# Prompt index scoring in `select`: score chains of two items interleaved, causal bias folded into the first head, early quadrant products re-spaced

A Trainium2 kernel in raw Bass, reviewed for correctness before it was run.

## The reference

~~~python
import math
import jax
import jax.numpy as jnp
from jax import lax
import numpy as np
D_MODEL = 2048
BATCH = 1
SEQ = 1024
DEPTH = 1
DEC_BATCH = 8
DEC_SEQ = 4
PAST_LEN = 8192
PAGE_SIZE = 128
ML_H = 4
ML_W = D_MODEL // 2
ML_DH = ML_W // ML_H
SA_H = 4
SA_W = D_MODEL // 4
SA_DH = SA_W // SA_H
MEM_H = 4
MEM_W = D_MODEL // 4
MEM_DH = MEM_W // MEM_H
MIX_W = ML_W + SA_W + MEM_W
IDX_H = 8
IDX_D = 64
IDX_SCALE = (IDX_H * IDX_D) ** -0.5
TOPK_MAX = 256
N_MEM = 256
CHUNK = 64
Q_BLOCK = 128
ROPE_THETA = 10000.0
EPS = 1e-6
F32 = jnp.float32
IN_SPLITS = (
    ('ml_q', ML_W), ('ml_k', ML_W), ('ml_v', ML_W), ('ml_o', ML_W), ('ml_z', ML_W),
    ('ml_i', ML_H), ('ml_f', ML_H),
    ('sa_q', SA_W), ('sa_k', SA_W), ('sa_v', SA_W), ('sa_z', SA_W),
    ('idx_q', IDX_H * IDX_D), ('idx_k', IDX_D), ('idx_w', IDX_H),
    ('mem_q', MEM_W), ('mem_z', MEM_W),
)
IN_W = sum(w for _, w in IN_SPLITS)
kernel_name = 'hymba_mlstm_dsa_memory_decode_step'
def rmsnorm(x, g):
    xf = x.astype(F32)
    y = xf * lax.rsqrt(jnp.mean(xf * xf, axis=-1, keepdims=True) + EPS)
    return (y * g.astype(F32)).astype(x.dtype)
def rope(x, pos):
    half = x.shape[-1] // 2
    inv = ROPE_THETA ** (-jnp.arange(half, dtype=F32) / half)
    ang = pos.astype(F32)[:, None] * inv[None, :]
    cos = jnp.cos(ang)[None, :, None, :]
    sin = jnp.sin(ang)[None, :, None, :]
    x1 = x[..., :half].astype(F32)
    x2 = x[..., half:].astype(F32)
    return jnp.concatenate([x1 * cos - x2 * sin, x1 * sin + x2 * cos], axis=-1).astype(x.dtype)
def split_proj(h):
    out = {}
    off = 0
    for name, w in IN_SPLITS:
        out[name] = h[..., off:off + w]
        off += w
    return out
def mix_in(x, g_pre, w_in):
    return split_proj(rmsnorm(x, g_pre) @ w_in)
def mix_out(x, a, b, c, w_out, g_post):
    hcat = jnp.concatenate([a, b, c], axis=-1)
    return x + rmsnorm(hcat @ w_out, g_post)
def mlstm_chunkwise(q, k, v, ig, lf, C0, n0, m0):
    B, L, H, D = q.shape
    c = math.gcd(L, CHUNK)
    nc = L // c
    def to_chunks(a):
        a = a.reshape((B, nc, c) + a.shape[2:])
        a = jnp.moveaxis(a, 3, 2)
        return jnp.moveaxis(a, 1, 0)
    causal = jnp.tril(jnp.ones((c, c), dtype=bool))
    def step(carry, xs):
        C, n, m = carry
        qc, kc, vc, igc, lfc = xs
        b = jnp.cumsum(lfc, axis=-1)
        a = jnp.where(causal, b[..., :, None] - b[..., None, :] + igc[..., None, :], -jnp.inf)
        m_t = jnp.maximum(b + m[..., None], jnp.max(a, axis=-1))
        inter = jnp.exp(b + m[..., None] - m_t)
        dmat = jnp.exp(a - m_t[..., None])
        s = jnp.einsum('bhtd,bhsd->bhts', qc, kc) * dmat
        num = jnp.einsum('bhts,bhsv->bhtv', s, vc) + inter[..., None] * jnp.einsum('bhtk,bhkv->bhtv', qc, C)
        qn = jnp.sum(s, axis=-1) + inter * jnp.einsum('bhtk,bhk->bht', qc, n)
        h = num / jnp.maximum(jnp.abs(qn), jnp.exp(-m_t))[..., None]
        m_new = m_t[..., -1]
        w_end = jnp.exp(b[..., -1:] - b + igc - m_new[..., None])
        decay = jnp.exp(b[..., -1] + m - m_new)
        C_new = decay[..., None, None] * C + jnp.einsum('bhs,bhsk,bhsv->bhkv', w_end, kc, vc)
        n_new = decay[..., None] * n + jnp.einsum('bhs,bhsk->bhk', w_end, kc)
        return (C_new, n_new, m_new), h
    xs = (to_chunks(q), to_chunks(k), to_chunks(v), to_chunks(ig), to_chunks(lf))
    (C, n, m), hs = lax.scan(step, (C0, n0, m0), xs)
    h = jnp.swapaxes(jnp.moveaxis(hs, 0, 1), 2, 3).reshape(B, L, H, D)
    return h, C, n, m
def mlstm_branch(p, b_gates, g_head, C0, n0, m0, dtype):
    B, L, _ = p['ml_q'].shape
    shp = (B, L, ML_H, ML_DH)
    q = p['ml_q'].reshape(shp).astype(F32)
    k = p['ml_k'].reshape(shp).astype(F32) * (ML_DH ** -0.5)
    v = p['ml_v'].reshape(shp).astype(F32)
    bg = b_gates.astype(F32)
    ig = p['ml_i'].astype(F32) + bg[:ML_H]
    lf = jax.nn.log_sigmoid(p['ml_f'].astype(F32) + bg[ML_H:])
    h, C, n, m = mlstm_chunkwise(q, k, v, ig, lf, C0.astype(F32), n0.astype(F32), m0.astype(F32))
    h = h * lax.rsqrt(jnp.mean(h * h, axis=-1, keepdims=True) + EPS)
    h = h.reshape(B, L, ML_W) * g_head.astype(F32)
    out = h * jax.nn.sigmoid(p['ml_o'].astype(F32)) * jax.nn.silu(p['ml_z'].astype(F32))
    return out.astype(dtype), C, n, m
def dsa_project(p, pos):
    B, L, _ = p['sa_q'].shape
    shp = (B, L, SA_H, SA_DH)
    q = rope(p['sa_q'].reshape(shp), pos)
    k = rope(p['sa_k'].reshape(shp), pos)
    v = p['sa_v'].reshape(shp)
    qi = rope(p['idx_q'].reshape(B, L, IDX_H, IDX_D), pos)
    ki = rope(p['idx_k'][:, :, None, :], pos)[:, :, 0, :]
    return q, k, v, qi, p['idx_w'], ki
def select_keys(qi, wi, ki, valid, n_sel):
    dots = jnp.einsum('bqhd,bkd->bqhk', qi.astype(F32), ki.astype(F32))
    sc = jnp.einsum('bqh,bqhk->bqk', wi.astype(F32) * IDX_SCALE, jax.nn.relu(dots))
    sc = jnp.where(valid[None], sc, -jnp.inf)
    top, idx = lax.top_k(sc, n_sel)
    return idx, top > -jnp.inf
def attend_selected(q, ks, vs, ok):
    s = jnp.einsum('bqhd,bqnhd->bqhn', q.astype(F32), ks.astype(F32)) * (SA_DH ** -0.5)
    s = jnp.where(ok[:, :, None, :], s, -jnp.inf)
    a = jax.nn.softmax(s, axis=-1)
    return jnp.einsum('bqhn,bqnhd->bqhd', a, vs.astype(F32))
def gather_rows(a, idx):
    return jax.vmap(lambda ab, ib: ab[ib])(a, idx)
def dsa_prompt(p, dtype):
    B, L, _ = p['sa_q'].shape
    pos = jnp.arange(L, dtype=jnp.int32)
    q, k, v, qi, wi, ki = dsa_project(p, pos)
    n_sel = min(TOPK_MAX, L // 4)
    qb = math.gcd(L, Q_BLOCK)
    def block(s0):
        q_b = lax.dynamic_slice_in_dim(q, s0, qb, axis=1)
        qi_b = lax.dynamic_slice_in_dim(qi, s0, qb, axis=1)
        wi_b = lax.dynamic_slice_in_dim(wi, s0, qb, axis=1)
        valid = pos[None, :] <= (s0 + jnp.arange(qb, dtype=jnp.int32))[:, None]
        idx, ok = select_keys(qi_b, wi_b, ki, valid, n_sel)
        return attend_selected(q_b, gather_rows(k, idx), gather_rows(v, idx), ok)
    o = lax.map(block, jnp.arange(0, L, qb, dtype=jnp.int32))
    o = jnp.moveaxis(o, 0, 1).reshape(B, L, SA_W)
    out = o * jax.nn.silu(p['sa_z'].astype(F32))
    return out.astype(dtype), k, v, ki
def dsa_sample(p, cache_k, cache_v, cache_kidx, page_table, dtype):
    Bd, T, _ = p['sa_q'].shape
    P = page_table.shape[1] * PAGE_SIZE
    pos = P + jnp.arange(T, dtype=jnp.int32)
    q, k, v, qi, wi, ki = dsa_project(p, pos)
    ki_past = cache_kidx[page_table].reshape(Bd, P, IDX_D).astype(ki.dtype)
    ki_all = jnp.concatenate([ki_past, ki], axis=1)
    n_sel = min(TOPK_MAX, (P + T) // 4)
    valid = jnp.arange(P + T, dtype=jnp.int32)[None, :] <= pos[:, None]
    idx, ok = select_keys(qi, wi, ki_all, valid, n_sel)
    in_past = (idx < P)[..., None, None]
    pc = jnp.minimum(idx, P - 1)
    phys = jax.vmap(lambda pt, ib: pt[ib])(page_table, pc // PAGE_SIZE)
    slot = pc % PAGE_SIZE
    jn = jnp.clip(idx - P, 0, T - 1)
    ks = jnp.where(in_past, cache_k[phys, slot].astype(k.dtype), gather_rows(k, jn))
    vs = jnp.where(in_past, cache_v[phys, slot].astype(v.dtype), gather_rows(v, jn))
    o = attend_selected(q, ks, vs, ok).reshape(Bd, T, SA_W)
    out = o * jax.nn.silu(p['sa_z'].astype(F32))
    return out.astype(dtype), k, v, ki
def mem_kv(mem, g_mem, w_mem_k, w_mem_v):
    B, M, _ = mem.shape
    mn = rmsnorm(mem, g_mem)
    return (mn @ w_mem_k).reshape(B, M, MEM_H, MEM_DH), (mn @ w_mem_v).reshape(B, M, MEM_H, MEM_DH)
def mem_branch(p, mk, mv, dtype):
    B, L, _ = p['mem_q'].shape
    q = p['mem_q'].reshape(B, L, MEM_H, MEM_DH).astype(F32)
    s = jnp.einsum('blhd,bmhd->bhlm', q, mk.astype(F32)) * (MEM_DH ** -0.5)
    a = jax.nn.softmax(s, axis=-1)
    o = jnp.einsum('bhlm,bmhd->blhd', a, mv.astype(F32)).reshape(B, L, MEM_W)
    return (o * jax.nn.silu(p['mem_z'].astype(F32))).astype(dtype)
def layer(x_p, x_s, st_C, st_n, st_m, c_k, c_v, c_kidx, c_mk, c_mv, page_table, mem_prompt,
          g_pre, w_in, b_gates, g_head, w_mem_k, w_mem_v, g_mem, w_out, g_post):
    B = x_p.shape[0]
    pp = mix_in(x_p, g_pre, w_in)
    C0 = jnp.zeros((B, ML_H, ML_DH, ML_DH), F32)
    n0 = jnp.zeros((B, ML_H, ML_DH), F32)
    m0 = jnp.zeros((B, ML_H), F32)
    a_p, pC, pn, pm = mlstm_branch(pp, b_gates, g_head, C0, n0, m0, x_p.dtype)
    b_p, pk, pv, pki = dsa_prompt(pp, x_p.dtype)
    pmk, pmv = mem_kv(mem_prompt, g_mem, w_mem_k, w_mem_v)
    c_p = mem_branch(pp, pmk, pmv, x_p.dtype)
    y_p = mix_out(x_p, a_p, b_p, c_p, w_out, g_post)
    ps = mix_in(x_s, g_pre, w_in)
    a_s, sC, sn, sm = mlstm_branch(ps, b_gates, g_head, st_C, st_n, st_m, x_s.dtype)
    b_s, sk, sv, ski = dsa_sample(ps, c_k, c_v, c_kidx, page_table, x_s.dtype)
    c_s = mem_branch(ps, c_mk, c_mv, x_s.dtype)
    y_s = mix_out(x_s, a_s, b_s, c_s, w_out, g_post)
    return y_p, y_s, (pC, pn, pm, pk, pv, pki, pmk, pmv, sC, sn, sm, sk, sv, ski)
def setup_inputs(seed: int = 0) -> dict:
    key = jax.random.key(seed)
    ks = jax.random.split(key, 24)
    n_pages = PAST_LEN // PAGE_SIZE
    n_used = DEC_BATCH * n_pages
    n_pool = n_used + (n_used + 3) // 4
    def nrm(k, shape, s=1.0):
        return s * jax.random.normal(k, shape, F32)
    page_table = jax.random.permutation(ks[10], n_pool)[:n_used].reshape(DEC_BATCH, n_pages).astype(jnp.int32)
    b_gates = jnp.concatenate([nrm(ks[14], (DEPTH, ML_H), 0.1), 3.0 + nrm(ks[15], (DEPTH, ML_H), 0.5)], axis=-1)
    return {
        'x_prompt': nrm(ks[0], (BATCH, SEQ, D_MODEL)),
        'x_sample': nrm(ks[1], (DEC_BATCH, DEC_SEQ, D_MODEL)),
        'state_mlstm_C': nrm(ks[2], (DEPTH, DEC_BATCH, ML_H, ML_DH, ML_DH), 0.05),
        'state_mlstm_n': nrm(ks[3], (DEPTH, DEC_BATCH, ML_H, ML_DH), 0.5),
        'state_mlstm_m': nrm(ks[4], (DEPTH, DEC_BATCH, ML_H)),
        'cache_k': nrm(ks[5], (DEPTH, n_pool, PAGE_SIZE, SA_H, SA_DH)),
        'cache_v': nrm(ks[6], (DEPTH, n_pool, PAGE_SIZE, SA_H, SA_DH)),
        'cache_kidx': nrm(ks[7], (DEPTH, n_pool, PAGE_SIZE, IDX_D)),
        'cache_mem_k': nrm(ks[8], (DEPTH, DEC_BATCH, N_MEM, MEM_H, MEM_DH)),
        'cache_mem_v': nrm(ks[9], (DEPTH, DEC_BATCH, N_MEM, MEM_H, MEM_DH)),
        'page_table': page_table,
        'mem_prompt': nrm(ks[11], (BATCH, N_MEM, D_MODEL)),
        'g_pre': 1.0 + nrm(ks[12], (DEPTH, D_MODEL), 0.05),
        'w_in': nrm(ks[13], (DEPTH, D_MODEL, IN_W), D_MODEL ** -0.5),
        'b_gates': b_gates,
        'g_head': 1.0 + nrm(ks[16], (DEPTH, ML_W), 0.05),
        'w_mem_k': nrm(ks[17], (DEPTH, D_MODEL, MEM_W), D_MODEL ** -0.5),
        'w_mem_v': nrm(ks[18], (DEPTH, D_MODEL, MEM_W), D_MODEL ** -0.5),
        'g_mem': 1.0 + nrm(ks[19], (DEPTH, D_MODEL), 0.05),
        'w_out': nrm(ks[20], (DEPTH, MIX_W, D_MODEL), MIX_W ** -0.5),
        'g_post': 1.0 + nrm(ks[21], (DEPTH, D_MODEL), 0.05),
    }
def reference(x_prompt, x_sample, state_mlstm_C, state_mlstm_n, state_mlstm_m, cache_k, cache_v,
              cache_kidx, cache_mem_k, cache_mem_v, page_table, mem_prompt, g_pre, w_in, b_gates,
              g_head, w_mem_k, w_mem_v, g_mem, w_out, g_post):
    xp, xs = x_prompt, x_sample
    per_layer = []
    for l in range(DEPTH):
        xp, xs, new = layer(xp, xs, state_mlstm_C[l], state_mlstm_n[l], state_mlstm_m[l],
                            cache_k[l], cache_v[l], cache_kidx[l], cache_mem_k[l], cache_mem_v[l],
                            page_table, mem_prompt, g_pre[l], w_in[l], b_gates[l], g_head[l],
                            w_mem_k[l], w_mem_v[l], g_mem[l], w_out[l], g_post[l])
        per_layer.append(new)
    (p_C, p_n, p_m, p_k, p_v, p_kidx, p_mem_k, p_mem_v,
     s_C, s_n, s_m, s_k, s_v, s_kidx) = [jnp.stack(a) for a in zip(*per_layer)]
    return (xp, xs, p_C, p_n, p_m, p_k, p_v, p_kidx, p_mem_k, p_mem_v, s_C, s_n, s_m, s_k, s_v, s_kidx)
_drawn_inputs = setup_inputs
def setup_inputs(seed=0):
    import zlib
    import numpy as np
    out = dict(_drawn_inputs(seed))
    spreads = {}
    factors = {}
    for name, (base, spread) in spreads.items():
        noise = np.random.default_rng([zlib.crc32(name.encode()), seed]).standard_normal(out[name].shape)
        drawn = base * np.exp(spread * noise) if base else spread * noise
        out[name] = jnp.asarray(drawn.astype(out[name].dtype))
    for name, factor in factors.items():
        out[name] = (out[name] * factor).astype(out[name].dtype)
    return out
~~~

## The kernel before

This version passed the check below.

Parts that the change does not touch are left out, as marked.

~~~python
import math
from contextlib import ExitStack
import numpy as np
import concourse.bass as bass
from concourse import mybir
F32 = mybir.dt.float32
I32 = mybir.dt.int32
U32 = mybir.dt.uint32
BF16 = mybir.dt.bfloat16
ALU = mybir.AluOpType
ACT = mybir.ActivationFunctionType
AX = mybir.AxisListType.X
P = 128
D = 2048
KT = D // P
SEQ = 1024
DEC_B, DEC_T = 8, 4
NS = DEC_B * DEC_T
TOK = SEQ + NS
QT = SEQ // P
ML_H, ML_D = 4, 256
ML_W = ML_H * ML_D
CHUNK = P
NCH = SEQ // CHUNK
H, DH = 4, 128
HW = H * DH
IDX_H, IDX_D = 8, 64
IDX_SCALE = (IDX_H * IDX_D) ** -0.5
N_MEM = 256
TOPK = 256
PAGE, N_PAGES, N_POOL = 128, 64, 640
PAST = PAGE * N_PAGES
EPS = 1e-6
C_Q, C_K, C_V, C_O, C_Z = (ML_W * j for j in range(5))
C_I = 5 * ML_W
C_F = C_I + ML_H
C_SQ = C_F + ML_H
C_SK, C_SV, C_SZ, C_IQ = (C_SQ + HW * j for j in range(1, 5))
C_IK = C_IQ + IDX_H * IDX_D
C_IW = C_IK + IDX_D
C_MQ = C_IW + IDX_H
C_MZ = C_MQ + HW
IN_W = C_MZ + HW
T_Q, T_K, T_MQ, T_IQ, T_IK, T_SLOTS = 0, 4, 8, 12, 16, 17
NEG = -3.0e38
TAKEN = -3.3e38
# ... lines 47 to 69 left out
class Program:
# ... lines 71 to 74 left out
    def sem(self, name):
        s = self.stage.enter_context(self.nc.semaphore(name))
        self.in_stage.append(s)
        return s
    def queue_sems(self, name, n):
        return [self.outer.enter_context(self.nc.semaphore(f"{name}{j}")) for j in range(n)]
# ... lines 81 to 95 left out
    def sb(self, name, shape, dt=F32, at=None):
        return (at or self.outer).enter_context(self.nc.sbuf_tensor(name, shape, dt))
    def ps(self, name, shape, at, dt=F32):
        return at.enter_context(self.nc.psum_tensor(name, shape, dt))
    def scratch(self, name, shape, dt=F32):
        return self.nc.dram_tensor(name, shape, dt, kind="Internal").ap()
# ... lines 102 to 112 left out
N_TILES = QT + 1
P_BANKS = 6
class Gates:
    def __init__(self, k, st, wide):
        S = k.sem
        T = lambda name, shape: k.sb("gate_" + name, shape, F32, at=st)
# ... lines 119 to 205 left out
class FirstProjection:
    MEM_K, MEM_V = -1, -2
    BLOCKS = [[(C_IQ, 288), (C_I, 8)], [(MEM_K, HW)], [(C_IQ + 288, 296)], [(MEM_V, HW)]]
    N_B = len(BLOCKS)
    GATES, INDEX, LAST = 1, 2, 3
    PIECES = {0: (4, (0, 14016)), 1: (2, (2368, 6464)), 2: (2, (11648, 14016)), 3: (2, (0, 4096))}
# ... lines 212 to 250 left out
def project_index(k):
    nc, ins, outs = k.nc, k.ins, k.outs
    S = k.sem
# ... lines 254 to 266 left out
    ROWS = QT + 3
# ... lines 268 to 615 left out
S_COLS = PAST // 4 + DEC_T
MID = -3.15e38
S_COLS = PAST // 4 + DEC_T
MID = -3.15e38
class Quads:
    ORDER = [(C_SQ, ACT.Copy), (C_SK, ACT.Copy), (C_MQ, ACT.Copy), (C_SV, ACT.Copy), (C_Q, ACT.Copy), (C_Q + 512, ACT.Copy),
             (C_K, ACT.Copy), (C_K + 512, ACT.Copy), (C_V, ACT.Copy), (C_V + 512, ACT.Copy), (C_SZ, ACT.Silu),
             (C_MZ, ACT.Silu), (C_Z, ACT.Silu), (C_Z + 512, ACT.Silu), (C_O, ACT.Sigmoid), (C_O + 512, ACT.Sigmoid)]
    TURNED = [C_MQ, C_Q, C_Q + 512]
    N = len(ORDER)
# ... lines 626 to 643 left out
LIMITS_IN, MERGE_IN, START_IN, IDS_IN, ROTARY_IN, DOTS_IN = 4, 5, 7, 8, 9, 12
def select(k):
    nc, ins, outs = k.nc, k.ins, k.outs
    S = k.sem
# ... lines 648 to 651 left out
    unit_turned, dotted, relu_s, summed = S("unit_turned"), S("unit_dotted"), S("unit_relu"), S("unit_summed")
    qz_ready, s_copied = S("qz_wz_ready"), S("decode_scores_copied")
    ki_again, ki_in, q_in, q_free = S("kiT_loaded_again"), S("kiT_loaded"), k.sems("qiT_loaded", 2), S("qiT_free")
    dots, relus, accs, biased = S("dots_ready"), S("relu_ready"), S("score_summed"), S("score_biased")
    order_sem = S("select_dve_order")
    causal_ready, sel_ready, (sel_out,) = S("causal_ready"), S("selection_ready"), k.queue_sems("selection_stored", 1)
# ... lines 658 to 674 left out
    UNITS = 32
    NQ = fq.N
# ... lines 677 to 686 left out
    with ExitStack() as st:
# ... lines 688 to 700 left out
        ktT = pout[:, 0:4, :].rearrange("p (u a) (b c) -> p u (a b) c", u=2, c=P)
        kiT = pout[:, 4:6, :].rearrange("p a n -> p (a n)")
        qiT = spare[:, :].rearrange("p (u j n) -> p u j n", u=2, n=P)
        causal = spare[:, :].rearrange("p (t n) -> p t n", t=2)
        vals = k.sb("vals", [P, TOPK], at=st)
        cidx = k.sb("cidx", [P, TOPK], U32, at=st)
        qi4 = vals[:, :].rearrange("p (u j n) -> p u j n", u=2, n=NS)
        ktn = k.sb("ktn", [P, NS], at=st)
        rn = k.sb("rn", [P, 16], at=st)
        iw = k.sb("iw", [P, 6, IDX_H], at=st)
        pick = k.sb("pick_sb", [P, 2, 8], at=st)
        nbias = k.sb("nbias", [P, DEC_T], at=st)
        kpos = k.sb("kpos_sb", [P, 512], at=st)
        qrel = k.sb("qrel_sb", [P, 2 * QT], at=st)
        slot0 = k.sb("slot0_sb", [P, 1], at=st)
        code = k.sb("slot_code", [P, 1], at=st)
# ... lines 717 to 723 left out
        lists = ss[0:NS, 1024:2048].bitcast(I32).rearrange("t (g n) -> t g n", g=4)
        merged, shift = vals[0:NS, :].bitcast(I32), cidx[0:NS, :].bitcast(I32)
        i1, place, slot, page = (spare[:, 64 * j:64 * (j + 1)].bitcast(I32) for j in range(4))
        is_new = spare[:, 256:320]
# ... lines 728 to 730 left out
        qb, prod = (f2[:, 1024 * j:1024 * (j + 1)].rearrange("p (c n) -> p c n", c=2) for j in range(2))
        def chunk(m):
            if m < 2:
                return sc23[:, m, :]
# ... lines 735 to 749 left out
        quarter = [eighth(flat[:, at:at + 2048]) for at in (6144, 4096, 8192, 10240, 12288)]
        kiT_late = k.area[:, 6144:7168]
        relu_i = k.area[:, 4096:6144].rearrange("p (m n) -> p m n", n=512)
        rows_a, rows_b, rows_d = eighth(k.area[:, 0:4096]), eighth(flat[:, 0:4096]), eighth(k.area[:, 4096:8192])
        part2, part3, qout = (fourth(pout[:, 2 * j:2 * j + 2, :]) for j in range(3))
        qk = f1.rearrange("p (u h d) -> p u h d", u=2, d=DH)
        rqk = f2[:, 0:1024].rearrange("p (h d) -> p h d", d=DH)
        ta = f2[:, 1024:2048].rearrange("p (a h d) -> p a h d", a=2, d=DH // 2)
        cs = spare[:, 512:768].rearrange("p (u a d) -> p u a d", u=2, a=2)
        keep_at = ss[:, 0:1536].rearrange("p (s q) -> p s q", q=P)
        mq = ss[0:NS, 1536:2048]
        block = st.enter_context(nc.Block())
        def items():
            for j in range(2):
                yield j, 2 + j, j, 0, (3 + j) * P
            for tile in range(4, QT):
                for f in range(2):
                    yield 2 * tile - 6 + f, tile, tile % 2, f, min((tile + 1) * P - 512 * f, 512)
        EARLY = [m for m, _, _, _, n in items() if n >= 3 * P]
        lo_, hi_ = slice(0, SEQ // 2), slice(SEQ // 2, SEQ)
        a11, a12, a21, a22 = (k.xT[:, c:c + 8, r] for r in (lo_, hi_) for c in (0, 8))
        def product_at(n, t):
            return bank[t // 2 * 2][:, 256 * (t % 2):256 * (t % 2) + 256] if fq.turned(n) else bank[t][:, 0:256]
        def rotated_in(n):
            return range(3 * (n - ROTARY_IN), 3 * (n - ROTARY_IN) + 3) if 0 <= n - ROTARY_IN < 3 else ()
        def turned_before(n, phase):
            if phase in (3, 5) and rotated_in(n):
                return [rotated_in(n)[(phase - 3) // 2]]
            if phase == 1 and rotated_in(n - 1):
                return [rotated_in(n - 1)[2]]
            return []
        @block.sync
        def _(sp):
            sp.dma_start(pick[:, :, :], ins["pick"].rearrange("p (s c) -> p s c", s=2)).then_inc(pick_in, 16)
# ... lines 784 to 789 left out
            for s2 in range(2):
                sp.dma_start(kiT[64 * s2:64 * s2 + 64, :], k.headT[0:IDX_D, T_IK, 0:SEQ]).then_inc(ki_in, 16)
            for name, dst in (("new_bias", nbias), ("qrel", qrel), ("slot0", slot0), ("cand_base", cbase)):
                sp.dma_start(dst[:], ins[name][:, :]).then_inc(small, 16)
            sp.dma_start(kpos[:], ins["kpos"][0:1, :].partition_broadcast(P)).then_inc(small, 16)
            sp.dma_start(new0[:], ins["new_ids"][0:1, 0:2 * NS].partition_broadcast(P)).then_inc(small, 16)
            sp.dma_start(iw[:, :, :], k.proj[2 * P:SEQ, C_IW:C_MQ].rearrange("(i p) h -> p i h", p=P)
                         ).then_inc(small, 16)
            for tile, u in ((2, 0), (3, 1)):
                sp.dma_start(qiT[:, u, :, :], k.headT[:, T_IQ:T_IK, tile * P:(tile + 1) * P]).then_inc(q_in[u], 16)
            def load_quarter(n, name):
                j = fq.PLACES[n][name]
# ... lines 802 to 810 left out
            for s2 in range(2):
                sp.dma_start(kiT_late[64 * s2:64 * s2 + 64, :], k.headT[0:IDX_D, T_IK, 0:SEQ]).then_inc(ki_again, 16)
            for tile in range(4, QT):
                sp.wait_ge(q_free, tile - 3)
                sp.dma_start(qiT[:, tile % 2, :, :], k.headT[:, T_IQ:T_IK, tile * P:(tile + 1) * P]
                             ).then_inc(q_in[tile % 2], 16)
            def load_next(n, name):
                j = fq.PLACES[n][name]
                if n + 1 < NQ:
                    for x in ("11", "21", "12", "22"):
                        if fq.PLACES[n + 1][x] == j:
                            load_quarter(n + 1, x)
            def store_quad(n, kind, t):
                lower, right = kind in (1, 2), kind >= 2
                if kind == 0:
                    sp.wait_ge(first_read, 8 * n + 4 + t + 1)
                elif fq.shaped(n):
                    sp.wait_ge(shaped, 12 * fq.shaped_before(n) + 4 * (kind - 1) + t + 1)
                else:
                    sp.wait_ge(sums_read, 20 * n + 4 * (kind + 1) + t + 1)
                if fq.turned(n):
                    r0, j = 256 * (t % 2) + (SEQ // 2 if lower else 0), t // 2 + (2 if right else 0)
# ... lines 833 to 929 left out
        def _(pool):
# ... lines 931 to 947 left out
            def settle(g, r):
# ... lines 949 to 951 left out
                if r == 0:
                    order.step(nc.gpsimd.tensor_scalar(level[:, cs_], over[:, cs_], 0.0, -2147483648.0, ALU.is_gt, ALU.mult))
                    order.step(nc.gpsimd.tensor_scalar(side[:, cs_], over[:, cs_], 0.0, 2.0, ALU.is_gt, ALU.mult))
                    order.step(nc.gpsimd.tensor_scalar(side[:, cs_], side[:, cs_], -1.0, None, ALU.add))
                else:
                    order.step(nc.gpsimd.tensor_tensor(over[:, cs_], over[:, cs_], side[:, cs_], ALU.mult))
                    order.step(nc.gpsimd.tensor_scalar(kept[:, cs_], over[:, cs_], 0.0, float(1 << (31 - r)), ALU.is_gt,
                                                       ALU.mult))
                    order.step(nc.gpsimd.tensor_tensor(level[:, cs_], level[:, cs_], kept[:, cs_], ALU.add))
# ... lines 961 to 970 left out
            for g in range(4):
                part = slice(NS * g, NS * g + NS)
                nc.gpsimd.dma_start(k.cand[:, g, :], cidx[part, :].bitcast(I32)).then_inc(cand_out, 16)
                nc.gpsimd.dma_start(v2[:, TOPK * g:TOPK * (g + 1)], vals[part, :]).then_inc(vals_in, 16)
            pool.wait_ge(starts_ready, 4)
            pool.wait_ge(cand_out, 64)
# ... lines 977 to 1010 left out
        def _(pe):
            def turn(n):
# ... lines 1013 to 1025 left out
                if n % 8 == 7:
                    pe.wait_ge(unit_turned, 2 * n + 2)
                    pe.sem_inc(pages_turned, 1)
            def dot(n):
                p = n // 8
# ... lines 1031 to 1036 left out
                for b2 in range(2):
                    half = slice(64 * b2, 64 * b2 + 64)
                    last = nc.tensor.matmul(bank[6 + n % 2][half, :], qz[:, 2 * p + b2, half], ktT[:, n % 2, :, half],
                                            start=True, stop=True)
                last.then_inc(dotted, 1)
            def total(n):
# ... lines 1043 to 1060 left out
                for b2 in range(2):
                    b = 2 * p + b2
                    last = nc.tensor.matmul(bank[6][:, 4 * p:4 * p + 4], qz[:, b, :],
                                            ktn[:, DEC_T * b:DEC_T * (b + 1)], start=b2 == 0, stop=b2 == 1)
            last.then_inc(dotted, 1)
            pe.wait_ge(relu_s, UNITS + 1)
            for p in range(4):
                last = nc.tensor.matmul(bank[7][:, 0:4], wz[:, 2 * p, :], rn[:, 4 * p:4 * p + 4],
                                        start=p == 0, stop=p == 3)
            last.then_inc(summed, 1)
            def early(i):
                at0 = fq.PLACES[0]
                t, phase, half = i // 2 % 4, i // 8, i % 2
                name, c0 = ("11", "21")[phase], 8 * phase
                if i == 0:
                    pe.wait_ge(s_copied, 5)
                if t == 0 and half == 0:
                    pe.wait_ge(q_loaded[at0[name]], 16)
                if phase == 1 and half == 0:
                    pe.wait_ge(first_read, t + 1)
                for c in range(4 * half, 4 * half + 4):
                    last = nc.tensor.matmul(bank[t][:, 0:256], k.xT[:, c0 + c, t * P:(t + 1) * P], quarter[at0[name]][:, c, :],
                                            start=phase == 0 and c == 0, stop=c == 7, skip_group_check=True)
                if half:
                    last.then_inc(product, 1)
            pe.wait_ge(ki_in, 32)
            pe.wait_ge(kt_a, UNITS)
            pe.wait_ge(kt_v, UNITS)
            pe.sem_inc(relus, 4)
            for m, tile, u, f, n in items():
                if f == 0:
                    pe.wait_ge(q_in[u], 16 * (tile // 2))
                if m == EARLY[4]:
                    pe.wait_ge(ki_again, 32)
                for h in range(IDX_H):
                    half = slice(64 * (h % 2), 64 * (h % 2) + 64)
                    if m == 0 and h == 3:
                        pe.wait_ge(s_copied, 5)
                    pe.wait_ge(relus, m * 8 + h + 1)
                    last = nc.tensor.matmul(bank[4 + h % 4][:, 0:n], qiT[half, u, h // 2, :],
                                            (kiT if m < EARLY[4] else kiT_late)[half, 512 * f:512 * f + n], start=True,
                                            stop=True)
                    last.then_inc(dots, 1)
                    if m in EARLY and h % 4 == 3:
                        early(2 * EARLY.index(m) + h // 4)
                if f == 1 or tile < 4:
                    pe.wait_ge(dots, m * 8 + 8)
                    pe.sem_inc(q_free, 1)
            pe.wait_ge(relus, 84)
            at = None
            def quad_decode(n):
                for c in range(KT):
                    for j in range(4):
                        name = f"{1 + c // 8}{1 + j // 2}"
                        last = nc.tensor.matmul(bank[4][NS * j:NS * (j + 1), 0:P], k.xT[:, c, SEQ:TOK],
                                                at[name][:, c % 8, P * (j % 2):P * (j % 2 + 1)], start=c == 0,
                                                stop=c == KT - 1, skip_group_check=True)
                last.then_inc(decoded, 1)
            def turn_groups(q):
                r, place = rows(q)[1], 2 * q
                pe.wait_ge(sa_done, q + 1)
                groups = [[rqk[0:r, H * g + h, :] for h in range(H)] for g in range(2)]
                if q == QT:
                    pe.wait_ge(mq_in, 16)
                    groups.append([mq[0:r, h * DH:(h + 1) * DH] for h in range(H)])
                for g, heads in enumerate(groups):
                    if place + g >= 2:
                        pe.wait_ge(g_kept, place + g - 1)
                    for j, x in enumerate(heads):
                        last = nc.tensor.transpose(rbank[g % 2][:, j * P:j * P + r], x, k.ident[0:r, 0:r])
                    last.then_inc(g_turned, 1)
            def quad(n):
                nonlocal at
                at = {name: quarter[j] for name, j in fq.PLACES[n].items()}
                loaded = lambda name: pe.wait_ge(q_loaded[fq.PLACES[n][name]], 16 * fq.uses(n, name))
                upper, lower = 0, SEQ // 2
                of_x = lambda c0, r0: lambda c, a, b: k.xT[:, c0 + c, r0 + a:r0 + b]
                of = lambda x: lambda c, a, b: x[:, c, a:b]
                for phase, (x, name, first_) in enumerate((
                        (of_x(0, upper), "11", True), (of_x(8, upper), "21", False), (of(rows_b), "11", True),
                        (of_x(0, lower), "X", True), (of_x(8, lower), "21", False), (of(rows_a), "12", True),
                        (of(rows_d), "22", False))):
                    for q in turned_before(n, phase):
# ... lines 1144 to 1147 left out
                    for t in (1, 3) if whole else range(4):
# ... lines 1149 to 1176 left out
                                loaded(name_)
                            quad_decode(n)
                        for c in range(8):
                            if whole:
                                u = t // 2
                                last = nc.tensor.matmul(bank[2 * u][:, :], at[name][:, c, P * u:P * (u + 1)], x(c, 0, SEQ // 2),
                                                        start=first_ and c == 0, stop=c == 7, skip_group_check=True)
                            else:
                                last = nc.tensor.matmul(bank[t][:, 0:256], x(c, t * P, (t + 1) * P), at[name][:, c, :],
                                                        start=first_ and c == 0, stop=c == 7, skip_group_check=True)
                        last.then_inc(product, 2 if whole else 1)
            at = {name: quarter[j] for name, j in fq.PLACES[0].items()}
            for name in ("12", "22"):
                pe.wait_ge(q_loaded[fq.PLACES[0][name]], 16)
            quad_decode(0)
            for n in range(NQ):
                quad(n)
        @block.scalar
        def _(act):
            for n in range(UNITS):
                act.wait_ge(unit_turned, 2 * n + 1)
                if n >= 2:
                    act.wait_ge(dotted, n - 1)
                nc.scalar.activation(ktT[:, n % 2, 0:4, :].rearrange("p a b -> p (a b)"), bank[4][:, :],
                                     ACT.Copy).then_inc(kt_a, 1)
                if n:
                    act.wait_ge(dotted, n)
                    if n > 4:
                        act.wait_ge(summed, (n - 5) // 2 + 1)
                    nc.scalar.activation(relu[:, (n - 1) % 4, :], bank[6 + (n - 1) % 2][:, :],
                                         ACT.Relu).then_inc(relu_s, 1)
            n = UNITS
            act.wait_ge(dotted, n)
            act.wait_ge(summed, (n - 5) // 2 + 1)
            nc.scalar.activation(relu[:, (n - 1) % 4, :], bank[6 + (n - 1) % 2][:, :], ACT.Relu).then_inc(relu_s, 1)
            act.wait_ge(dotted, n + 1)
            nc.scalar.activation(rn[:], bank[6][:, 0:16], ACT.Relu).then_inc(relu_s, 1)
            act.wait_ge(summed, UNITS // 2)
            for m, tile, u, f, n in items():
                for h in range(IDX_H):
                    act.wait_ge(dots, m * 8 + h + 1)
                    act.wait_ge(accs, m * 8 + h + 1)
                    nc.scalar.activation(relu_i[:, h % 4, 0:n], bank[4 + h % 4][:, 0:n], ACT.Relu).then_inc(relus, 1)
                if m in EARLY:
                    kind, t = EARLY.index(m) // 4, EARLY.index(m) % 4
                    act.wait_ge(product, 4 * kind + t + 1)
                    nc.scalar.activation((part2, qout)[kind][:, t, :], product_at(0, t), ACT.Copy).then_inc(first_read, 1)
            def tally(g, r):
                if r:
                    act.wait_ge(bias_set[g], r)
                elif g == 0:
                    act.wait_ge(causal_out, 16 * 2)
                for x, j in enumerate(range(3 * g, 3 * g + 3)):
                    if x == 2:
                        act.wait_ge(counted[g], 3 * r + 1)
                    elif r or g:
                        act.wait_ge(counted[1 - g], 3 * (r + g - 1) + x + 2)
                    nc.scalar.activation(signs[j % 2][:, 0:widths[j]], spans[j], ACT.Sign,
                                         bias=bias[:, j:j + 1].bitcast(F32) if r else 0.0, scale=1.0,
                                         accum_out=count[:, j:j + 1]).then_inc(counted[g], 1)
# ... lines 1237 to 1241 left out
                place, at_ = 2 * q, slice(r0, r0 + r)
                if q:
                    act.wait_ge(r_stored, 16 * q)
                for g in range(3 if q == QT else 2):
                    act.wait_ge(g_turned, place + g + 1)
                    nc.scalar.activation(keep_at[:, 4 * g:4 * g + 4, 0:r],
                                         rbank[g % 2][:, :].rearrange("p (h q) -> p h q", q=P)[:, :, 0:r], ACT.Copy
                                         ).then_inc(g_kept, 1)
                top = T_IQ if q == QT else T_MQ
                act.wait_ge(g_kept, place + top // 4)
                act.dma_start(k.headT[:, 0:top, at_], keep_at[:, 0:top, 0:r]).then_inc(r_stored, 16)
            def quad(n):
                function = fq.function(n)
                for kind, out in enumerate((part2, qout)):
                    for t in range(4):
                        if n:
                            act.wait_ge(product, 28 * n + 4 * kind + t + 1)
                            if kind == 0:
                                act.wait_ge(sums_read, 20 * (n - 1) + 16 + t + 1)
                            else:
                                act.wait_ge(quad_out[t], 64 * n)
                            nc.scalar.activation(out[:, t, :], product_at(n, t), function if kind else ACT.Copy
                                                 ).then_inc(first_read, 1)
                        if kind == 0 and t == 3:
                            act.wait_ge(decoded, n + 1)
                            act.wait_ge(decode_out, 64 * n)
                            nc.scalar.activation(pout_dec[:, :], bank[4][:, 0:P], function).then_inc(decode_read, 1)
                        if n:
                            tallies(n, 4 * kind + t, 1)
                    if kind == 0:
                        for q in turned_before(n, 1):
                            keep_groups(q)
                tallies(n, 8 if n else 0, 16 if n else 24)
                if n == LIMITS_IN + 1:
                    for m, t, u, f, wd in items():
                        act.wait_ge(sel_ready, t - 1)
                        act.dma_start(k.sel[t * P:(t + 1) * P, 512 * f:512 * f + wd], chunk(m)[:, 0:wd]).then_inc(sel_out, 16)
                for q in turned_before(n, 3):
                    keep_groups(q)
                for kind in (2, 3, 4):
                    if kind == 3:
                        for q in turned_before(n, 5):
                            keep_groups(q)
                    for t in range(4) if fq.shaped(n) else ():
                        act.wait_ge(sums_read, 20 * n + 4 * kind + t + 1)
                        nc.scalar.activation(qout[:, t, :], qout[:, t, :], function).then_inc(shaped, 1)
            act.wait_ge(accs, 84)
            for n in range(NQ):
                quad(n)
            act.wait_ge(r_stored, 16 * N_TILES)
        @block.vector
        def _(dve):
# ... lines 1294 to 1321 left out
            order.then()
            dve.sem_inc(qz_ready, 1)
            dve.sem_inc(wz_ready, 1)
            for n in range(1, UNITS):
                keep_keys(n)
# ... lines 1327 to 1331 left out
            for j in range(4):
                nc.vector.tensor_copy(ss[:, 512 * j:512 * (j + 1)], bank[j][:, :]).then_inc(s_copied, 1)
            nc.vector.tensor_tensor(ss[:, S_COLS - DEC_T:], bank[7][:, 0:4], nbias[:], ALU.add).then_inc(s_copied, 1)
            order(nc.vector.tensor_scalar(iw[:], iw[:], IDX_SCALE, None, ALU.mult))
            order(nc.vector.tensor_scalar(code[:], slot0[:], 4096.0, None, ALU.mult))
            def early_sum(i):
                at0, part = fq.PLACES[0], slice(2 * (i % 4), 2 * (i % 4) + 2)
                if 0 <= i < 4:
                    dve.wait_ge(x_sums, i + 1)
                    nc.vector.tensor_tensor(rows_b[:, part, :], a22[:, part, :], a21[:, part, :], ALU.subtract
                                            ).then_inc(x_sums, 1)
                elif i == 5:
                    for name in ("12", "22"):
                        dve.wait_ge(q_loaded[at0[name]], 16)
                    nc.vector.tensor_tensor(quarter[at0["X"]], quarter[at0["22"]], quarter[at0["12"]], ALU.subtract
                                            ).then_inc(w_sums, 1)
            dve.sem_inc(accs, 4)
            for m, tile, u, f, n in items():
                dst = chunk(m)[:, 0:n]
                nc.vector.tensor_scalar(dst, kpos[:, 0:n], qrel[:, 2 * tile + f:2 * tile + f + 1], NEG, ALU.is_gt,
                                        ALU.mult).then_inc(biased, 1)
                dve.wait_ge(biased, m + 1)
                for h in range(IDX_H):
                    dve.wait_ge(relus, m * 8 + h + 5)
                    if h:
                        dve.wait_ge(accs, m * 8 + h + 4)
                    nc.vector.scalar_tensor_tensor(dst, relu_i[:, h % 4, 0:n], iw[:, tile - 2, h:h + 1], dst, ALU.mult,
                                                   ALU.add).then_inc(accs, 1)
                    if m in EARLY and h % 4 == 3:
                        early_sum(2 * EARLY.index(m) + h // 4 - 1)
            dve.wait_ge(accs, 84)
            def causal_tiles():
                for t in range(2):
                    nc.vector.tensor_scalar(causal[:, t, :], kpos[:], qrel[:, 2 * t:2 * t + 1], NEG, ALU.is_gt,
                                            ALU.mult).then_inc(causal_ready, 1)
            def candidates(i, what):
                if what == 0:
                    order.step(nc.vector.max(m8s[:], ss[:]))
                elif what == 1:
                    order(nc.vector.tensor_copy(vals[:, 8 * i:8 * i + 8], m8s[:]))
                    order.step(nc.vector.max_index(c8s[:], m8s[:], ss[:]))
                else:
                    order(nc.vector.tensor_copy(cidx[:, 8 * i:8 * i + 8], c8s[:]))
                    order.step(nc.vector.match_replace(out=ss[:], in_to_replace=m8s[:], in_values=ss[:], imm_value=TAKEN))
            def limits():
# ... lines 1377 to 1380 left out
            def above_low(j):
                at_ = scratch[:, 0:widths[j]]
                order.step(nc.vector.tensor_scalar(at_, spans[j], low[:, j:j + 1], None, ALU.is_gt))
                order.step(nc.vector.tensor_reduce(above[:, j:j + 1], at_, AX, ALU.add))
            def choose():
# ... lines 1386 to 1395 left out
            def mark(j):
# ... lines 1397 to 1400 left out
                order.step(nc.vector.scalar_tensor_tensor(eq, prefix[:, 0:n], left, eq, ALU.is_le, ALU.mult))
                order.step(nc.vector.scalar_tensor_tensor(eq, spans[j], cut[:, j:j + 1], eq, ALU.is_gt, ALU.add))
                nc.vector.tensor_scalar(spans[j], eq, -1.0, -NEG, ALU.add, ALU.mult).then_inc(sel_ready, 1)
            def merge(i):
                if i == 0:
# ... lines 1406 to 1418 left out
            def splice(g):
# ... lines 1420 to 1424 left out
                order.step(nc.vector.tensor_tensor(shift, lists[:, g, :], merged, ALU.subtract))
                nc.vector.scalar_tensor_tensor(shift, kpos[0:NS, 0:TOPK], first[:, g:g + 1], shift, ALU.is_ge,
                                               ALU.mult).then_inc(list_ready, 1)
                dve.wait_ge(list_ready, 2 * g)
# ... lines 1429 to 1439 left out
            def look_up(x, what):
                lo = slice(32 * x, 32 * x + 32)
                if what == 0:
                    order.step(nc.vector.tensor_tensor(hit, kpos[:, 0:N_PAGES].unsqueeze(1).to_broadcast([P, 32, N_PAGES]),
                                                       page[:, lo].unsqueeze(2).to_broadcast([P, 32, N_PAGES]), ALU.is_equal))
                elif what == 1:
                    if x == 0:
                        dve.wait_ge(table_in, 16)
# ... lines 1448 to 1452 left out
            def row_ids():
# ... lines 1454 to 1456 left out
                order.step(nc.vector.tensor_tensor(k.rids[:], slot[:], place[:], ALU.add))
                order(nc.vector.tensor_scalar(k.rbias[:], k.rids[:], float(N_POOL * PAGE), NEG, ALU.is_ge, ALU.mult))
                order(nc.vector.tensor_scalar(k.rowid[:], k.rids[:], float(N_POOL * PAGE - 1), None, ALU.min))
                order.then()
                dve.sem_inc(gc_ready, 1)
            rotary = Order(dve, sa_ord)
            def rotate(q, what):
# ... lines 1464 to 1470 left out
                else:
                    rotate_sums(nc.vector, rotary, r, rqk, ta, DH // 2)
                    dve.sem_inc(sa_done, 1)
            def key_dots(n):
                c, q = n % 4, n % 4 // 2
# ... lines 1476 to 1532 left out
            def quad(n):
# ... lines 1534 to 1551 left out
                for kind, (out, x) in enumerate(((part2, part2), (part3, part2), (qout, part2), (qout, part3), (qout, part2))):
                    for t in range(4):
                        dve.wait_ge(product, 28 * n + 4 * (kind + 2) + t + 1)
                        if kind == 1:
                            dve.wait_ge(sums_read, 20 * n + t + 1)
                        if kind >= 2:
                            dve.wait_ge(sums_read, 20 * n + 4 * (kind - 2 if kind == 3 else 0) + t + 1)
                            dve.wait_ge(quad_out[t], 16 * (4 * n + kind - 1))
                        nc.vector.tensor_tensor(out[:, t, :], x[:, t, :], product_at(n, t), ALU.add).then_inc(sums_read, 1)
                        choosing(n, 8 + 4 * kind + t)
            for n in range(NQ):
                quad(n)
SCALE = DH ** -0.5
O_W = 512
O_B = D // O_W
A_UNITS = QT * H
A_LAG = 6
def attend_bc(k):
    nc, ins, outs = k.nc, k.ins, k.outs
    S = k.sem
# ... lines 1572 to 1596 left out
    HT = KT // 2
    k.w_a = lambda b: k.area[:, HT * O_W * b:HT * O_W * (b + 1)].rearrange("p (c n) -> p c n", c=HT)
    QUADS = 16
    FIRST_QUAD = 6
    with ExitStack() as st:
        T = lambda name, shape, dt=F32: k.sb("at_" + name, shape, dt, at=st)
# ... lines 1603 to 1742 left out
        def _(pe):
# ... lines 1744 to 1804 left out
            def turn_p(s):
# ... lines 1806 to 1813 left out
                last.then_inc(p_turned, 1)
            def dots(s):
                t, h = s // H, s % H
                if h == 0:
# ... lines 1818 to 1997 left out
        def _(dve):
# ... lines 1999 to 2044 left out
            order.step(nc.vector.scalar_tensor_tensor(lt[:, TOPK:], nd[:], SCALE, nbias, ALU.mult, ALU.add))
            nc.vector.tensor_reduce(stat[:, 0:1], lt[:], AX, ALU.max, negate=True).then_inc(pd_max, 1)
            def set_spread(c, src, done):
                nc.vector.tensor_copy(spread[:, c, :, :].rearrange("p g (j x) -> p g j x", x=36)[:, :, :, 0:H],
# ... lines 2049 to 2079 left out
            def logits(s):
# ... lines 2081 to 2091 left out
                dve.sem_inc(read, 1)
                nc.vector.tensor_reduce(nm[:, u:u + 1], lg[:, 0:wd], AX, ALU.max, negate=True).then_inc(max_ready, 1)
            def finish(s):
                t, h, u = s // H, s % H, s % 2
# ... lines 2096 to 2136 left out
UNITS = NCH * ML_H
UNIT_WORDS = 4 * (4 * ML_D + V1 + 2 * P)
# ... lines 2139 to 2163 left out
LAG = 5
DEC = DEC_B * ML_H
def mix_out(k):
    nc, ins, outs = k.nc, k.ins, k.outs
    S = k.sem
# ... lines 2169 to 2201 left out
    HT = KT // 2
    LATE = 10
    K_SCALE = ML_D ** -0.5
    with ExitStack() as st:
        T = lambda name, shape: k.sb("mo_" + name, shape, F32, at=st)
# ... lines 2207 to 2672 left out
        def _(pe):
            def turn(n):
# ... lines 2675 to 2679 left out
                last.then_inc(turned, 1)
            def dots(n):
                pe.wait_ge(qk_kept, n + 1)
                if n >= 1:
# ... lines 2684 to 2834 left out
            pe.wait_ge(gq_in, 16 * 2 * O_B)
            nc.tensor.matmul(acc1[:, 0:1], same_row[:, :], ss[:, 0, 0:1], start=True, stop=True).then_inc(totalled, 1)
def build(nc, ins, outs):
    k = Program(nc, ins, outs)
# ... lines 2839 to 2876 left out
def tables():
    pos = np.concatenate([np.arange(SEQ), np.tile(PAST + np.arange(DEC_T), DEC_B)]).astype(np.float32)
# ... lines 2879 to 2911 left out
VIEWS = {
# ... lines 2913 to 2920 left out
OUTS = {
# ... lines 2922 to 2932 left out
def kernel(**inputs):
# ... lines 2934 to 2938 left out
    ins = {n: nc.dram_tensor(f"in_{n}", a.shape, mybir.dt.from_np(a.dtype), kind="ExternalInput").ap()
           for n, a in arrays.items()}
    outs = {n: nc.dram_tensor(f"out_{n}", s, F32, kind="ExternalOutput").ap() for n, (s, _) in OUTS.items()}
# ... lines 2942 to 2945 left out
~~~

## The change

The prompt's index scores are built head by head. Each head's add into a chunk used to wait for the add just before it. The new `chains()` generator alternates between the two items of a pair, so VectorE waits only for the add two places back. The full-width bias pass is replaced by one 128-column triangular tile, `diag`, added while head 0 is written; unmasked columns are simply multiplied. The first quadrant's early matmuls are spread over the new order, and the last two follow the first decode product so that TensorE stays busy.

~~~diff
--- before.py
+++ after.py
@@ -764,9 +764,17 @@
                 yield j, 2 + j, j, 0, (3 + j) * P
             for tile in range(4, QT):
                 for f in range(2):
                     yield 2 * tile - 6 + f, tile, tile % 2, f, min((tile + 1) * P - 512 * f, 512)
-        EARLY = [m for m, _, _, _, n in items() if n >= 3 * P]
+        def chains():
+            made = list(items())
+            for pair in range(len(made) // 2):
+                for h in range(IDX_H):
+                    for m, tile, u, f, n in made[2 * pair:2 * pair + 2]:
+                        yield pair, h, m, tile, u, f, n
+        EARLY = {(pair, h): j for j, (pair, h) in enumerate(
+            [(0, 1), (0, 3), (0, 5), (0, 7), (1, 3), (1, 7), (2, 3), (2, 7), (3, 2), (3, 5), (3, 7), (4, 2), (4, 5), (4, 7)])}
+        LATE_KEYS = 6
         lo_, hi_ = slice(0, SEQ // 2), slice(SEQ // 2, SEQ)
         a11, a12, a21, a22 = (k.xT[:, c:c + 8, r] for r in (lo_, hi_) for c in (0, 8))
         def product_at(n, t):
             return bank[t // 2 * 2][:, 256 * (t % 2):256 * (t % 2) + 256] if fq.turned(n) else bank[t][:, 0:256]
@@ -1072,9 +1080,9 @@
                 at0 = fq.PLACES[0]
                 t, phase, half = i // 2 % 4, i // 8, i % 2
                 name, c0 = ("11", "21")[phase], 8 * phase
                 if i == 0:
-                    pe.wait_ge(s_copied, 5)
+                    pe.wait_ge(s_copied, 4)
                 if t == 0 and half == 0:
                     pe.wait_ge(q_loaded[at0[name]], 16)
                 if phase == 1 and half == 0:
                     pe.wait_ge(first_read, t + 1)
@@ -1086,28 +1094,26 @@
             pe.wait_ge(ki_in, 32)
             pe.wait_ge(kt_a, UNITS)
             pe.wait_ge(kt_v, UNITS)
             pe.sem_inc(relus, 4)
-            for m, tile, u, f, n in items():
-                if f == 0:
+            for i, (pair, h, m, tile, u, f, n) in enumerate(chains()):
+                half = slice(64 * (h % 2), 64 * (h % 2) + 64)
+                if h == 0 and (f == 0 or tile < 4):
                     pe.wait_ge(q_in[u], 16 * (tile // 2))
-                if m == EARLY[4]:
+                if m == LATE_KEYS and h == 0:
                     pe.wait_ge(ki_again, 32)
-                for h in range(IDX_H):
-                    half = slice(64 * (h % 2), 64 * (h % 2) + 64)
-                    if m == 0 and h == 3:
-                        pe.wait_ge(s_copied, 5)
-                    pe.wait_ge(relus, m * 8 + h + 1)
-                    last = nc.tensor.matmul(bank[4 + h % 4][:, 0:n], qiT[half, u, h // 2, :],
-                                            (kiT if m < EARLY[4] else kiT_late)[half, 512 * f:512 * f + n], start=True,
-                                            stop=True)
-                    last.then_inc(dots, 1)
-                    if m in EARLY and h % 4 == 3:
-                        early(2 * EARLY.index(m) + h // 4)
-                if f == 1 or tile < 4:
-                    pe.wait_ge(dots, m * 8 + 8)
-                    pe.sem_inc(q_free, 1)
-            pe.wait_ge(relus, 84)
+                if i == 3:
+                    pe.wait_ge(s_copied, 5)
+                pe.wait_ge(relus, i + 1)
+                nc.tensor.matmul(bank[4 + i % 4][:, 0:n], qiT[half, u, h // 2, :],
+                                 (kiT if m < LATE_KEYS else kiT_late)[half, 512 * f:512 * f + n], start=True, stop=True
+                                 ).then_inc(dots, 1)
+                if m % 2 and (pair, h) in EARLY:
+                    early(EARLY[pair, h])
+                if m % 2 and h == IDX_H - 1:
+                    pe.wait_ge(dots, i + 1)
+                    pe.sem_inc(q_free, 2 if pair == 0 else 1)
+            pe.wait_ge(relus, 81)
             at = None
             def quad_decode(n):
                 for c in range(KT):
                     for j in range(4):
@@ -1188,8 +1194,11 @@
             at = {name: quarter[j] for name, j in fq.PLACES[0].items()}
             for name in ("12", "22"):
                 pe.wait_ge(q_loaded[fq.PLACES[0][name]], 16)
             quad_decode(0)
+            early(14)
+            early(15)
+            pe.wait_ge(relus, 84)
             for n in range(NQ):
                 quad(n)
         @block.scalar
         def _(act):
@@ -1211,15 +1220,14 @@
             nc.scalar.activation(relu[:, (n - 1) % 4, :], bank[6 + (n - 1) % 2][:, :], ACT.Relu).then_inc(relu_s, 1)
             act.wait_ge(dotted, n + 1)
             nc.scalar.activation(rn[:], bank[6][:, 0:16], ACT.Relu).then_inc(relu_s, 1)
             act.wait_ge(summed, UNITS // 2)
-            for m, tile, u, f, n in items():
-                for h in range(IDX_H):
-                    act.wait_ge(dots, m * 8 + h + 1)
-                    act.wait_ge(accs, m * 8 + h + 1)
-                    nc.scalar.activation(relu_i[:, h % 4, 0:n], bank[4 + h % 4][:, 0:n], ACT.Relu).then_inc(relus, 1)
-                if m in EARLY:
-                    kind, t = EARLY.index(m) // 4, EARLY.index(m) % 4
+            for i, (pair, h, m, tile, u, f, n) in enumerate(chains()):
+                act.wait_ge(dots, i + 1)
+                act.wait_ge(accs, i + 1)
+                nc.scalar.activation(relu_i[:, i % 4, 0:n], bank[4 + i % 4][:, 0:n], ACT.Relu).then_inc(relus, 1)
+                if m % 2 and EARLY.get((pair, h), 0) % 2:
+                    kind, t = EARLY[pair, h] // 8, EARLY[pair, h] // 2 % 4
                     act.wait_ge(product, 4 * kind + t + 1)
                     nc.scalar.activation((part2, qout)[kind][:, t, :], product_at(0, t), ACT.Copy).then_inc(first_read, 1)
             def tally(g, r):
                 if r:
@@ -1253,13 +1261,13 @@
             def quad(n):
                 function = fq.function(n)
                 for kind, out in enumerate((part2, qout)):
                     for t in range(4):
-                        if n:
+                        if n or (kind == 1 and t == 3):
                             act.wait_ge(product, 28 * n + 4 * kind + t + 1)
                             if kind == 0:
                                 act.wait_ge(sums_read, 20 * (n - 1) + 16 + t + 1)
-                            else:
+                            elif n:
                                 act.wait_ge(quad_out[t], 64 * n)
                             nc.scalar.activation(out[:, t, :], product_at(n, t), function if kind else ACT.Copy
                                                  ).then_inc(first_read, 1)
                         if kind == 0 and t == 3:
@@ -1345,21 +1353,32 @@
                         dve.wait_ge(q_loaded[at0[name]], 16)
                     nc.vector.tensor_tensor(quarter[at0["X"]], quarter[at0["22"]], quarter[at0["12"]], ALU.subtract
                                             ).then_inc(w_sums, 1)
             dve.sem_inc(accs, 4)
-            for m, tile, u, f, n in items():
-                dst = chunk(m)[:, 0:n]
-                nc.vector.tensor_scalar(dst, kpos[:, 0:n], qrel[:, 2 * tile + f:2 * tile + f + 1], NEG, ALU.is_gt,
-                                        ALU.mult).then_inc(biased, 1)
-                dve.wait_ge(biased, m + 1)
-                for h in range(IDX_H):
-                    dve.wait_ge(relus, m * 8 + h + 5)
-                    if h:
-                        dve.wait_ge(accs, m * 8 + h + 4)
-                    nc.vector.scalar_tensor_tensor(dst, relu_i[:, h % 4, 0:n], iw[:, tile - 2, h:h + 1], dst, ALU.mult,
-                                                   ALU.add).then_inc(accs, 1)
-                    if m in EARLY and h % 4 == 3:
-                        early_sum(2 * EARLY.index(m) + h // 4 - 1)
+            diag = vals[:, 0:P]
+            nc.vector.tensor_scalar(diag, kpos[:, 0:P], qrel[:, 0:1], NEG, ALU.is_gt, ALU.mult).then_inc(biased, 1)
+            for i, (pair, h, m, tile, u, f, n) in enumerate(chains()):
+                dst, x, by = chunk(m)[:, 0:n], relu_i[:, i % 4, 0:n], iw[:, tile - 2, h:h + 1]
+                dve.wait_ge(relus, i + 5)
+                if h:
+                    dve.wait_ge(accs, i + 3)
+                    if h == 1:
+                        dve.wait_ge(biased, m + 2)
+                    nc.vector.scalar_tensor_tensor(dst, x, by, dst, ALU.mult, ALU.add).then_inc(accs, 1)
+                elif f == 0 and tile >= 4:
+                    dve.sem_inc(biased, 1)
+                    nc.vector.tensor_scalar(dst, x, by, None, ALU.mult).then_inc(accs, 1)
+                else:
+                    if n > P:
+                        nc.vector.tensor_scalar(dst[:, 0:n - P], x[:, 0:n - P], by, None, ALU.mult).then_inc(biased, 1)
+                    else:
+                        dve.sem_inc(biased, 1)
+                    if m == 0:
+                        dve.wait_ge(biased, 1)
+                    nc.vector.scalar_tensor_tensor(dst[:, n - P:n], x[:, n - P:n], by, diag, ALU.mult, ALU.add
+                                                   ).then_inc(accs, 1)
+                if m % 2 and (pair, h) in EARLY:
+                    early_sum(EARLY[pair, h])
             dve.wait_ge(accs, 84)
             def causal_tiles():
                 for t in range(2):
                     nc.vector.tensor_scalar(causal[:, t, :], kpos[:], qrel[:, 2 * t:2 * t + 1], NEG, ALU.is_gt,
~~~

## The check

The check is the build for the chip, then a run in the instruction-level simulator with its race detector on. The run must end, and the outputs must be finite and agree with the reference within bounds. The ways it can end:

A. it passes
B. a data race: two accesses to the same memory (SBUF, PSUM or DRAM) that nothing orders, a PSUM bank conflict among them
C. a semaphore race: a wait that different increments can meet, or an increment or clear that is not ordered with a wait and can change what the wait sees
D. deadlock or hang: instructions wait on each other for ever, whether the build finds the cycle, the simulator stops, or the run times out
E. NaN or inf turns up in an output or on the way
F. wrong values: finite, but they differ from the reference by more than the check allows
G. a read of memory that was never written or still holds another tile's data, or an access out of bounds
H. the build refuses the kernel: no space, an operand or instruction that the hardware rules do not allow, or a check of the builder such as low-precision accumulation
I. the chip stops the program with an error

## The review, before the run

**Chain counts.** There are 10 items in 5 pairs, so `i` runs 0..79.
- TensorE reuses bank `4 + i % 4` after `relus >= i+1`. With the initial 4, that is relu i-4.
- ScalarE reuses its `relu_i` slot after `accs >= i+1`, which is chain i-4.
- VectorE reads after `relus >= i+5`, which is relu i.
- The add two back is `accs >= i+3`, which is chain i-2, the previous write of the same `dst`. These all agree.
- `relus >= 81` means relu 76, the last reader of bank 4, so `quad_decode(0)` is safe there. `relus >= 84` follows before the quads.

**qiT and keys.** `q_free` goes 2, 3, 4, 5, 6. SP waits for 1..4, so tiles 4 and 5 load after pair 0, tile 6 after pair 1 and tile 7 after pair 2. Each `sem_inc` follows a wait on `dots`. The `q_in` targets 16/32/48 match. `LATE_KEYS = 6` equals the old `EARLY[4]`. `qout`, which overlays `kiT`, is first written at i=59, after every chain with m<6.

**Early products.**
- ScalarE copies at odd j = 1..13 wait for `product` 1..7.
- The eighth copy is in `quad(0)`, kind 1, t 3, waiting for 8. TensorE supplies it with `early(15)`, which needs only `first_read >= 4`.
- Quad 0 uses `ACT.Copy`, so the function is unchanged, and `first_read` still totals 8.
- No cycle: ScalarE waits for `decoded` and then `product`, in the order TensorE issues them.
- `early_sum` still receives 0..3 and 5.
- `s_copied >= 4` covers banks 0–3; chain 3 has already waited for 5.

**Bias.** The last 128 columns of every odd item, and of item 0, are the diagonal block. There `kpos > qrel` reduces to column > partition, which is `qrel[:, 0:1]` for tile 0. Even items of tiles 4–7 need no mask. Every column of `dst` is written at head 0. The old bias was -0.0 where unmasked, so sums should be unchanged. `diag` lies in `vals` (also `qi4`); the query reads precede the decode scores, and candidates come after `accs >= 84`.

**biased.** It counts `diag`=1, then one per item, 11 in all. Head 1 waits for m+2. Each sequencer `sem_inc` comes when earlier engine increments have already been waited for, so counts cannot be met out of turn.

**Same-engine reads on VectorE.** This file puts a wait on every such dependency: `order.step`, `sums_read`, `accs`, and the new `dve.wait_ge(biased, 1)` for `diag`. The VectorE page of the Trainium skill says that in-order issue does not make a read after write safe, naming a per-partition scalar operand.

The scalar operand here is `iw`. It is scaled just before the loop by `order(nc.vector.tensor_scalar(iw[:], iw[:], IDX_SCALE, None, ALU.mult))`. Plain `order` does not wait; `step` and `then` do.

In the old loop, `dve.wait_ge(biased, m + 1)` came before the first `scalar_tensor_tensor`. Since `biased` was raised by a later VectorE instruction, that wait also covered `iw`.

In the new loop, chain 0 has n=384 and takes the `n > P` branch. `nc.vector.tensor_scalar(dst[:, 0:n - P], x[:, 0:n - P], by, ...)` reads `iw[:, 0, 0:1]` first, and `dve.wait_ge(biased, 1)` comes only after it.

The only wait between the scaling and this read is `relus >= 5`. That leads to relu 0, which needs `dots` and `accs >= 1`. The `accs` value comes from `dve.sem_inc(accs, 4)`, a sequencer increment that does not wait for the scaling to finish. `s_copied` was raised before the scaling. So nothing orders the write of `iw` before this read. Later reads are covered.

Two VectorE instructions (`code`, `diag`) sit between, so the values would probably be right. A detector that goes by semaphores should still report it.

**Least trusted:** the first partial `tensor_scalar` of chain 0 reading `by`.

A 0.30, B 0.58, C 0.04, D 0.03, E 0.01, F 0.02, G 0.01, H 0.01, I 0.00

Forecast: B.

## The result

The version failed with a data race.

~~~text
RaceCondition: Single-core race (core 0)
READ(iw) without proper synchronization with prior op WRITE(iw) which is DVE instruction #201, but this READ is only synchronized with DVE instructions through #195.
Prior Instruction I-10820 : DVE TensorScalarPtr out=[dt.float32@iw_set:[[48, 128], [1, 48]]] in=[dt.float32@iw_set:[[48, 128], [1, 48]], 0.04419417382415922] op0=AluOpType.mult reverse0=False op1=AluOpType.bypass reverse1=False apply_transpose=False is_tensor_scalar_addr=False is_scalar_tensor_tensor=False is_tensor_tensor_scan=False negate_second_output=False  update:S[select_dve_order]++1
Current Instruction I-10825 : DVE TensorScalarPtr wait:S[relu_ready]>=5 out=[dt.float32@scores_of_tiles_2_3_set:[[1024, 128], [1, 256]]] in=[dt.float32@area_set+4096:[[10240, 128], [1, 256]], dt.float32@iw_set:[[48, 128], [1, 1]]] op0=AluOpType.mult reverse0=False op1=AluOpType.bypass reverse1=False apply_transpose=False is_tensor_scalar_addr=False is_scalar_tensor_tensor=False is_tensor_tensor_scan=False negate_second_output=False  update:S[score_biased]++1
~~~

## The repair

A later version passed the same check. Against the failing version:

~~~diff
--- before.py
+++ after.py
@@ -1349,18 +1349,19 @@
                     nc.vector.tensor_tensor(rows_b[:, part, :], a22[:, part, :], a21[:, part, :], ALU.subtract
                                             ).then_inc(x_sums, 1)
                 elif i == 5:
                     for name in ("12", "22"):
                         dve.wait_ge(q_loaded[at0[name]], 16)
                     nc.vector.tensor_tensor(quarter[at0["X"]], quarter[at0["22"]], quarter[at0["12"]], ALU.subtract
                                             ).then_inc(w_sums, 1)
             dve.sem_inc(accs, 4)
             diag = vals[:, 0:P]
+            order.then()
             nc.vector.tensor_scalar(diag, kpos[:, 0:P], qrel[:, 0:1], NEG, ALU.is_gt, ALU.mult).then_inc(biased, 1)
             for i, (pair, h, m, tile, u, f, n) in enumerate(chains()):
                 dst, x, by = chunk(m)[:, 0:n], relu_i[:, i % 4, 0:n], iw[:, tile - 2, h:h + 1]
                 dve.wait_ge(relus, i + 5)
                 if h:
                     dve.wait_ge(accs, i + 3)
                     if h == 1:
                         dve.wait_ge(biased, m + 2)
                     nc.vector.scalar_tensor_tensor(dst, x, by, dst, ALU.mult, ALU.add).then_inc(accs, 1)
~~~

## Why

**The fault.** Before the loop, VectorE scales the head weights in place: `order(nc.vector.tensor_scalar(iw[:], iw[:], IDX_SCALE, None, ALU.mult))`. The first trip of the new loop reads them as the per-partition scalar `by`. No wait that covers that write sits between it and that read.

**Which trip.** `items()` yields item 0 as tile 2 with f = 0 and n = 3 * 128 = 384. Chain 0 has h = 0 and tile below 4, so it takes the last branch. Since n > P, it issues `nc.vector.tensor_scalar(dst[:, 0:n - P], x[:, 0:n - P], by, None, ALU.mult).then_inc(biased, 1)` over 256 columns. The message agrees: its current instruction writes `[1, 256]` of `scores_of_tiles_2_3_set`, reads one column of `iw_set`, waits for `relu_ready` to reach 5 and raises `score_biased`. The prior instruction multiplies `iw` by 0.0441…, which is `IDX_SCALE`.

**Why the one wait does not order them.** `dve.wait_ge(relus, i + 5)` asks for 5 at i = 0: TensorE's `pe.sem_inc(relus, 4)` plus relu 0. Relu 0 needs chain 0's matmul and `accs >= 1`. That `accs` value comes from `dve.sem_inc(accs, 4)`, which does not wait for the scaling to finish. TensorE's `pe.wait_ge(s_copied, 5)` does not carry it either: it comes only at i = 3, and the instructions that raise `s_copied` are issued before the scaling.

This fits the numbers in the message. The five instructions printed just before the scaling each raise `s_copied`. If VectorE instructions are numbered in code order they are #196 to #200, and the scaling is #201. No wait that VectorE has passed covers those five when chain 0 reads, which leaves "synchronized with DVE instructions through #195".

**What the old loop had.** The bias pass for item 0 was a later VectorE instruction that raised `biased`, and `dve.wait_ge(biased, m + 1)` stood before the first `scalar_tensor_tensor`. Waiting for a later instruction of the same engine also covered `iw`, and that version passed. The change keeps such a wait, under `if m == 0: dve.wait_ge(biased, 1)`, but places it after the partial multiply. It protects the read of `diag` and comes too late for the first read of `by`.

**The repair.** It is one line, `order.then()`, before `diag` is made. The scaling raises `select_dve_order`, as the message shows, and `order.then()` makes VectorE wait for that count before it goes on. Every later read of `iw` follows that wait. This is a real ordering of the write before the read, not a way of quieting the checker. Nothing else differs from the failing version, so the interleaved chains, the re-spaced early products, the `biased` counts and the `diag` tile needed no change to pass.

**Not settled.** The class behind `order` is among the lines left out. That a plain `order(...)` call adds no wait, and that `then()` does, is read from its uses and from the two results. Moving the wait for `biased` to reach 1 ahead of the partial multiply should also work, by the reasoning that held for the old loop; not run.

## On a chip

Probably no harm as issued: the Trainium skill's page "VectorE: DVE Perf Modes" reports a stale per-partition scalar when two VectorE instructions follow each other without a semaphore, and says that one intervening VectorE instruction removes it; here the writes of `code` and `diag` stand between. Correctness would rest on that spacing and not on a wait. A stale read would apply unscaled weights to head 0 over 256 columns of tile 2's scores; not run on a chip.

## The review in hindsight

The review was right in letter and place. The deciding step was to look beyond the buffers that the change introduces, to the per-partition scalar `iw`, and ask which wait covered its scaling. It then saw that the removed `dve.wait_ge(biased, m + 1)` had done so, and that the first instruction in the new branch reads `by` ahead of the wait that is left.

It closed the remaining way out by following `relus >= 5` back through `accs` to `dve.sem_inc(accs, 4)`, which shows that the wait carries no news of the scaling. It also separated the chip's likely behaviour from what a semaphore-based detector reports, so the two intervening instructions did not talk it out of the forecast.

Its statement that plain `order` does not wait was an inference, because the class is left out; the message bears it out. The places it cleared stayed as they were in the version that passed.

## What to carry to other kernels

A wait often orders more than the buffer it was written for. When a change removes it or moves it down, list every operand of each instruction that now runs ahead of it, the small per-partition scalars included, and find the wait that covers each one's last write. Being issued in order on one VectorE queue is not such a wait, and a count reached through a `sem_inc` with no covering wait or explicit drain in front of it does not show that the engine instructions issued before it have finished. The first trip of a loop deserves its own trace, since later trips can be covered by waits that the first has not reached.
